# A change to a kernel

A Trainium2 kernel in raw Bass. Each change is traced through the code before it is run; then its result is given, and at the end why.

## The inputs

From the reference program:

~~~python
D_MODEL = 1024
BATCH = 1
SEQ = 512
DEPTH = 2
CHUNK = 64
Q_BLOCK = 128
D_MIX = D_MODEL
N_GROUPS = 4
GROUP_WIDTH = D_MIX // N_GROUPS
HEAD_DIM = 64
GROUP_HEADS = GROUP_WIDTH // HEAD_DIM
MLA_Q_LORA = D_MODEL // 4
MLA_KV_LORA = D_MODEL // 8
MLA_NOPE = HEAD_DIM
MLA_ROPE = HEAD_DIM // 2
MLA_V = HEAD_DIM
ROPE_BASE = 10000.0
DIFF_QK = HEAD_DIM // 2
IDX_HEADS = 8
IDX_DIM = 32
TOPK_MAX = 256
CONV_WIDTH = 3
NUM_BUCKETS = 32
MAX_DISTANCE = 128
N_BIAS_HEADS = 2 * GROUP_HEADS + GROUP_HEADS
NORM_EPS = 1e-6
NEG = -1e30
IN_COLS = sum(w for _, w in IN_SPLITS)
DEPTH_2 = 1
MIX_WIDTH = D_MODEL
N_HEADS = MIX_WIDTH // HEAD_DIM
N_HEADS_B = N_HEADS // 4
N_HEADS_A = N_HEADS - N_HEADS_B
WIDTH_A = N_HEADS_A * HEAD_DIM
WIDTH_B = N_HEADS_B * HEAD_DIM
DILATED_PATTERNS = ((128, 1), (512, 4), (2048, 16))
DIL_BLOCK = 128
MOBA_BLOCK = 256
MOBA_TOPK = 3
MOBA_QCHUNK = 64
N_MEM = 256
CROSS_HEADS = 4
CROSS_HEAD_DIM = D_MODEL // CROSS_HEADS
REL_BUCKETS = 32
def setup_inputs(seed=0):
    out = dict(first_inputs(seed))
    for name, value in second_inputs(seed + 1).items():
        if name != "x":
            out[name + "_2"] = value
    return out
def setup_inputs(seed=0):
    import zlib
    import numpy as np
    out = dict(_drawn_inputs(seed))
    spreads = {}
    factors = {'mla_qa_g': 8.0,
     'mla_kva_g': 7.48,
     'g_out_b_2': 3.321,
     'g_cross_2': 8.0,
     'g_mem_2': 8.0,
     'g_ffn2_2': 3.751}
    for name, (base, spread) in spreads.items():
        noise = np.random.default_rng([zlib.crc32(name.encode()), seed]).standard_normal(out[name].shape)
        drawn = base * np.exp(spread * noise) if base else spread * noise
        out[name] = __import__('jax').numpy.asarray(drawn.astype(out[name].dtype))
    for name, factor in factors.items():
        out[name] = (out[name] * factor).astype(out[name].dtype)
    return out
~~~

## The kernel

This version passes the check below. Parts that the changes do not touch are left out, as marked.

~~~python
from contextlib import ExitStack
import numpy as np
import concourse.bass as bass
from concourse import mybir
P = 128
S = 512
D = 1024
KC = D // P
NT = S // P
NQB = S // P
DEPTH = 2
CHUNK = 64
# ... lines 13 to 16 left out
HD = 64
EPS = 1e-6
NEG = 1e30
TAKEN = -3e38
RING = 4
SLOT = 8 * P
# ... lines 23 to 26 left out
P_NORM, P_QA, P_KVA, P_SUBLN, P_CONV, P_LINIT, P_LCOMP, P_LAM = 0, 8, 10, 11, 12, 18, 19, 20
N_PAR = P_LAM + 4 * 32
G_FFN1, G_MIX, G_OUT, G_CROSS, G_MEM, G_FFN2, G_FINAL, G_FIRST = range(0, 64, 8)
N_GAIN = 64
ARENA = 27304
FW = 640
N_B1, N_B2 = 12, 16
B2_EARLY = 9
F32 = mybir.dt.float32
# ... lines 36 to 43 stand in the diff
TAKE = ("QI0", "QI1", "KR", "KI", "CQ0", "CQ1", "CKV", "BQ0", "BK0", "VT0", "BQ1", "BK1", "VT1", "UK", "UV", "UQ",
        "GT0", "GT1", "GT2", "GT3", "DB0", "VT2", "DB1", "VT3", "SQ0", "SK0", "SQ1", "SK1", "DC0", "DC1",
# ... lines 46 to 51 left out
JOB = {name: n for n, name in enumerate(JOBS)}
# ... lines 53 to 55 left out
TAKE_FROM = [STREAM.index(name) for name in TAKE]
SLOT_OF = {name: i for i, name in enumerate(TAKE)}
# ... lines 58 to 132 left out
IDX_AT = ((0, 0), (0, 4), (1, 0), (1, 4), (2, 0), (2, 4))
LATENT_AT = ((2, 5), (2, 7), (3, 1))
# ... lines 135 to 143 stand in the diff
def step_qb(s):
    return QB_ORDER[s // 2 % 4 if s < B_STEPS else s % 4]
# ... lines 146 to 163 left out
    plan, at = [], 0
# ... lines 165 to 250 left out
def build(nc, x, wstream, params, gains, tab1, tab2, hot1, hot2, rope, ident_in, mem, lines1, lines2, out):
    ctx = ExitStack()
    with ctx:
# ... lines 254 to 261 left out
        def sem(name):
            return ctx.enter_context(nc.semaphore(name))
        def bank(name):
            return ctx.enter_context(nc.psum_tensor(name, [P, S], F32))
        proj = [bank("proj0"), bank("proj1")]
        score = [bank("score0"), bank("score1")]
        turned = [bank("turned0"), bank("turned1")]
        opsum = [bank("o0"), bank("o1")]
        ring = sb("ring", [P, RING, SLOT])
        wlo = over("wlo", "ring", [P, RING, SLOT])
        whi = sb("whi", [P, 2, SLOT])
        xT = sb("xT", [P, KC, S])
# ... lines 274 to 289 left out
        par = sb("par", [P, N_PAR])
        gain = sb("gain", [P, N_GAIN])
# ... lines 292 to 298 left out
        at = [0]
# ... lines 300 to 307 left out
        bias1 = view(N_B1 + 1, S)
# ... lines 309 to 314 left out
        ropes = view(2, S)
        bq_hi, bk_hi = over("bq_hi", "yT", [P, 2, S], 4 * S), over("bk_hi", "yT", [P, 2, S], 6 * S)
        bq_lo, bk_lo, cq_lo, ck_lo = (over(name, "arena", [P, 2, S], at[0] + 2 * S * n)
                                      for n, name in enumerate(("bq_lo", "bk_lo", "cq_lo", "ck_lo")))
# ... lines 319 to 324 stand in the diff
        dU = tmp
        index = view(NQB - 1, S)
# ... lines 327 to 332 left out
        oB = krope
        oBsq = cbias[:, 0:2, :]
# ... lines 335 to 340 stand in the diff
        bias2 = view(N_B2 + 1, S)
        qlo2, klo2 = over("qlo2", "arena", [P, 2, S], at[0]), over("klo2", "arena", [P, 2, S], at[0] + 2 * S)
# ... lines 343 to 353 left out
        cq_hi2, ck_hi2 = over("cq_hi2", "arena", [P, KC, S], at2 + 2 * D), over("ck_hi2", "arena", [P, KC, MEM], (N_B2 + 1) * S)
        cq_lo2, ck_lo2 = over("cq_lo2", "arena", [P, KC, S], at[0] - KC * S), over("ck_lo2", "arena", [P, KC, MEM], at2 + 6 * D)
        at[0] = at2
# ... lines 357 to 361 left out
        wload = [sem(f"wload{s}") for s in range(RING)]
        hi_ready = sem("hi_ready")
        lo_ready, pool_lo_ready = sem("lo_ready"), sem("pool_lo_ready")
        part_done = sem("part_done")
# ... lines 366 to 371 stand in the diff
        bias1_masked, zero2_set, gain2_ready = sem("bias1_masked"), sem("zero2_set"), sem("gain2_ready")
        job_done = sem("job_done")
        job_free = [sem("job_free0"), sem("job_free1")]
# ... lines 375 to 385 left out
        wt_ready = sem("wt_ready")
# ... lines 387 to 399 left out
        v_turned, v_copied = sem("v_turned"), sem("v_copied")
# ... lines 401 to 406 stand in the diff
        rrow_step = sem("rrow_step")
# ... lines 408 to 442 left out
        def wait_out(eng, L, *names):
            for b in range(2):
                last = max((JOB[name] for name in names if bank_of(L, name) == b), default=None)
                if last is not None:
                    eng.wait_ge(job_free[b], uses(L, JOBS[last]) + 1)
        def wait_out2(eng, *jobs):
            for j in jobs:
                eng.wait_ge(job_free[j % 2], j // 2 + 1)
        def slot_used(eng, n):
            for at, j0, parts in ((FFN1_AT, FFN1_JOB, 0), (FFN2_AT, FFN2_JOB, 2 * KC)):
                if at <= n < at + 2 * FC:
                    eng.wait_ge(job_done, j0 + n - at + 1)
                    return
                m = n - at - 2 * FC
                if 0 <= m < 3 * KC:
                    if m % 3 < 2:
                        eng.wait_ge(part_done, parts + m // 3 * 2 + m % 3 + 1)
                    else:
                        eng.wait_ge(job_done, j0 + 2 * FC + m // 3 + 1)
                    return
            name = MIX_TAKE[n - PAIR_AT]
            if name in V_FIRST:
                eng.wait_ge(kv_part, V_FIRST.index(name) + 1)
            else:
# ... lines 467 to 500 stand in the diff
            for L in range(DEPTH):
                for i in range(LAYER_SLOTS):
                    sp.wait_ge(job_done, layer_job(L, JOBS[SLOT_JOB[i]]) + 1)
                    if i == SLOT_OF["UV"]:
# ... lines 505 to 510 stand in the diff
                src = bass.AP(wstream.tensor, block * P * SLOT + u * 4 * P, [[SLOT, P], [P * SLOT, 2], [1, 4 * P]])
                sp.dma_start(ring[:, n % RING, :].rearrange("p (b n) -> p b n", b=2), src).then_inc(wload[n % RING], 16)
            def load2(first, last):
                for n in range(first, last):
                    if n + RING < N_SLOTS:
                        slot_used(sp, n)
                        if is_kv(n + RING, KC):
                            load_v(n + RING)
                        else:
                            load(stream_of(n + RING), n % RING)
            def load_ffn(n0, j0):
                with sp.Fori(0, FC // 2) as i:
                    for s in range(4):
                        sp.wait_ge(job_done, i * 4 + (j0 + s + 1))
                        load(i * 4 + (stream_of(n0) + s + RING), s)
                load2(n0 + 2 * FC, n0 + FFN_SLOTS)
            def load_bias2(heads):
                for h in heads:
                    sp.dma_start(bias2[:, h, :], bass.AP(lines2.tensor, h * FW, [[1, P], [1, S]])).then_inc(bias2_loaded, 16)
            load_bias2(range(B2_EARLY))
            load_ffn(FFN1_AT, FFN1_JOB)
            sp.wait_ge(job_done, FFN1_JOB + FFN_JOBS)
            load_bias2(range(B2_EARLY, N_B2))
            sp.dma_start(memnat, mem.rearrange("(t p) d -> p t d", p=P)).then_inc(mem_loaded, 16)
            load2(PAIR_AT, FFN2_AT)
            load_ffn(FFN2_AT, FFN2_JOB)
            for n in range(8):
                t, half = n // 2, n % 2
                sp.wait_ge(onat_ready[half], t + 1)
                sp.dma_start(out[t * P:(t + 1) * P, half * S:(half + 1) * S], onat[:, t, half * S:(half + 1) * S])\
                    .then_inc(out_saved, 16)
            sp.wait_ge(out_saved, 16 * 8)
        @block.gpsimd
        def _(pool):
# ... lines 545 to 548 left out
            pool.memset(halves[0:HD, 0:1], 1.0).then_inc(ones_set, 1)
            pool.memset(halves[HD:P, 1:2], 1.0).then_inc(ones_set, 1)
            def root(n):
                pool.tensor_tensor(ms[:, 0:n], ms[:, 0:n], mhalf[:, 0:n], ALU.pow).then_inc(root_ready, 1)
            def make_low(s, h, count):
                pool.wait_ge(hi_ready, count)
                return pool.tensor_tensor(rounded(wlo[:, s, :]), ring[:, s, :], whi[:, h, :], ALU.subtract)
# ... lines 556 to 566 left out
                    add_square((n - 1) * KC + c, (n - 1) * (KC - 1) + c, c)
            pool.wait_ge(ones_set, 5)
# ... lines 569 to 580 stand in the diff
                        if on_pool(i):
                            make_low(i % RING, half_of(i), L * LAYER_SPLIT + (split_no(i) + 1)).then_inc(pool_lo_ready, 1)
                def after_low(i):
                    pool.wait_ge(pool_lo_ready, L * POOL_LOWS + (low_no(i) + 1))
                rows = slice(HD, HD + 32)
                prepare_after("QI1")
# ... lines 587 to 592 stand in the diff
                prepare_after("CQ0")
                for name in IDX_JOBS[:3]:
                    prepare_after(name)
                pool.wait_ge(mean_ready, L * 2 + 2)
# ... lines 597 to 602 stand in the diff
                    pool.tensor_tensor(kA[rows, h, :], krope[rows, 0, :], krope[rows, 1, :], ALU.add).then_inc(kA_ready, 1)
                pool.wait_ge(kA_ready, L * 4 + 4)
                def q_rope(h, low):
                    after_low(low)
                    wait_out(pool, L, f"UQ{h}")
                    pool.tensor_tensor(qA[rows, h, :], qA[rows, h, :], ropes[rows, 0, :], ALU.mult).then_inc(rope_step, 1)
                    pool.tensor_tensor(swq[rows, h, :], swq[rows, h, :], ropes[rows, 1, :], ALU.mult).then_inc(rope_step, 1)
# ... lines 610 to 623 left out
                def c_bias(a):
# ... lines 625 to 631 left out
                    pool.tensor_tensor(cbias[:, n % 4, 0:width(qb)], index[:, qb - 1, 0:width(qb)],
                                       rising(bias1[:, 8 + 2 * pair + h, :], width(qb)), ALU.add).then_inc(cbias_ready, 1)
# ... lines 634 to 668 left out
            pool.memset(bias2[:, N_B2, :], 0.0).then_inc(zero2_set, 1)
            def mix_low(name):
                if name in MIX_PREP and on_pool(MIX_PREP[name]):
                    n = MIX_PREP[name]
                    make_low(n % RING, half_of(n), split_no(n) + 1).then_inc(pool_lo_ready, 1)
# ... lines 674 to 698 left out
        @block.tensor
        def _(pe):
# ... lines 701 to 724 stand in the diff
                n = w.shape[1]
                for t in range(blocks):
# ... lines 727 to 740 left out
            def products(b, s, h, blocks, hi, lo, rhs, first=True, last=True, there=None):
                for n, k in enumerate(blocks):
# ... lines 743 to 745 left out
                    for p, (w, v) in enumerate(((whi[:, h, cols], hi), (whi[:, h, cols], lo), (wlo[:, s, cols], hi))):
                        mm = pe.matmul(b, rounded(w), rounded(rhs(v, k)), start=(first and n == 0 and p == 0),
                                       stop=(last and n == len(blocks) - 1 and p == 2))
                return mm
# ... lines 750 to 756 stand in the diff
                        k = X_ORDER[n]
                        cols = slice(k * P, (k + 1) * P)
# ... lines 759 to 762 left out
                    if n == LOW_LAG:
                        pe.wait_ge(lo_ready, 1)
                    if n >= LOW_LAG:
                        k = X_ORDER[n - LOW_LAG]
# ... lines 767 to 772 stand in the diff
                def parts_ready(i):
                    if on_pool(i):
# ... lines 775 to 781 left out
                def in_chunk(name, k, there=None):
# ... lines 783 to 786 left out
                    mm = products(proj[bank_of(L, name)][:, :], i % RING, half_of(i), [k], hhi, hlo, chunk_of,
# ... lines 788 to 793 left out
                def raw_slot(name):
                    i = SLOT_OF[name]
                    pe.wait_ge(wload[i % RING], L * (16 * LAYER_SLOTS // RING) + 16 * (i // RING + 1))
                    return ring[:, i % RING, :]
# ... lines 798 to 804 left out
                        mm = pe.transpose(V_BANK[n][:, t * P:(t + 1) * P], vstage[:, n % 2, t * P:(t + 1) * P], ident[:, :])
                    mm.then_inc(v_turned, 1)
                def turn_w(k):
                    if k == 4:
                        pe.wait_ge(wt_ready, L + 1)
                        for t in range(NT):
                            mm = pe.matmul(opsum[0][:, 8 * t:8 * (t + 1)], wT[:, t * P:(t + 1) * P], ident[0:8, 0:8],
                                           start=True, stop=True)
                        mm.then_inc(wi_turned, 1)
                def spread_there(k):
# ... lines 815 to 818 left out
                if L == 0:
                    first_job(proj[bank_of(L, "QI0")][:, :])
                else:
                    in_job("QI0", h_there)
                in_job("QI1", spread_there)
# ... lines 824 to 835 stand in the diff
                        for i in range(4):
                            h, qb = idx_unit(n + i)
# ... lines 838 to 842 left out
                for n, name in enumerate(IDX_JOBS):
# ... lines 844 to 873 left out
                def up_v(half):
                    w, b = raw_slot("UV"), opsum[1]
                    pe.wait_ge(up_out, L * 4 + 2 + half)
                    for t in range(2):
                        tok = (2 * half + t) * P
# ... lines 879 to 913 left out
                def scores(s):
# ... lines 915 to 938 left out
                    if branch == "A":
                        for b in range(2):
                            hh, q, W = 2 * pair + b, slice(qb * P, (qb + 1) * P), width(qb)
                            pe.matmul(score[b][:, 0:W], qA[0:96, hh, q], kA[0:96, hh, 0:W], start=True, stop=True).then_inc(score_done, 1)
# ... lines 943 to 1007 left out
            def bank2(j):
                pe.wait_ge(job_free[j % 2], j // 2)
                return proj[j % 2]
            def job2(j, n, hi, lo, there=None):
                b = bank2(j)
                pe.wait_ge(pool_lo_ready if on_pool(n) else lo_ready, low_no(n) + 1)
                products(b[:, :], n % RING, half_of(n), range(KC), hi, lo, chunk_of, there=there).then_inc(job_done, 1)
# ... lines 1015 to 1035 left out
            def ffn(j0, n0, norm, r):
                s0 = low_no(n0)
                def up_jobs(i, first=False):
                    for s in range(4):
                        j = j0 + s
                        pe.wait_ge(job_free[j % 2], i * 2 + j // 2)
# ... lines 1042 to 1048 left out
                with pe.Fori(0, 2) as i:
                    for c in range(4):
                        j = j1 + c
                        pe.wait_ge(job_free[j % 2], i * 2 + j // 2)
# ... lines 1053 to 1070 left out
            def kv_chunk(name, k):
# ... lines 1072 to 1084 left out
                else:
                    u, t = n % 2, k // 4
                    kk, tok = 4 * u + k % 4, slice(t * P, (t + 1) * P)
# ... lines 1088 to 1161 left out
            def pv2(s):
# ... lines 1163 to 1169 left out
                for kb in range(qb + 1):
                    for h in range(2):
                        at_v = kb * P + h * HD
# ... lines 1173 to 1277 left out
            for n in range(8):
                t, half = n // 2, n % 2
# ... lines 1280 to 1288 left out
                for c in range(4):
                    if t == 0:
                        pe.wait_ge(xg_ready, 4 * half + c + 1)
                    mm = pe.transpose(final_bank[n][:, c * P:(c + 1) * P], yT[:, 4 * half + c, t * P:(t + 1) * P], ident[:, :])
                mm.then_inc(final_turned, 1)
        @block.scalar
        def _(act):
            for t in range(NT):
                act.dma_start(xnat[:, t, :], x[t * P:(t + 1) * P, :]).then_inc(x_loaded[t], 16)
                if t == 0:
                    act.dma_start(ident[:, :], ident_in).then_inc(ident_loaded, 16)
            def square_x(tok):
# ... lines 1301 to 1314 stand in the diff
                act.activation(sq[:, c % 3, :] if c < KC - 1 else sq_last, xT[:, c, :], ACT.Square).then_inc(sq_ready, 1)
            def high(src, dst, ready, scale=1.0):
                act.activation(rounded(dst), src, ACT.Copy, scale=scale).then_inc(ready, 1)
            def make_high(s, h, half=None):
                if half is None:
                    high(ring[:, s, :], whi[:, h, :], hi_ready)
                elif half == 0:
                    act.activation(rounded(whi[:, h, 0:SLOT // 2]), ring[:, s, 0:SLOT // 2], ACT.Copy)
                else:
                    high(ring[:, s, SLOT // 2:SLOT], whi[:, h, SLOT // 2:SLOT], hi_ready)
            def make_high2(n, half=None):
                if half != 1:
                    act.wait_ge(wload[n % RING], 16 * (n // RING + 1))
                    slot_used(act, half_before(n))
                make_high(n % RING, half_of(n), half)
            def high_h(c, gain_ap):
                high(xT[:, c, :], hhi[:, c, :], hh_ready, gain_ap)
            def copy_R(spreads):
                act.wait_ge(spread_done, spreads)
                act.activation(R[:, :], turned[1][:, :], ACT.Copy).then_inc(R_ready, 1)
            def softmax_exp(n, i, W, total=None):
                act.wait_ge(min_ready, n)
                act.activation(prob[:, i, 0:W], prob[:, i, 0:W], ACT.Exp, bias=negmax[:, i:i + 1], scale=-1.0,
                               accum_out=rowsum[:, i:i + 1] if total is None else total).then_inc(exp_ready, 1)
            def copy_turned(g, W, turns, pvs):
# ... lines 1340 to 1342 left out
                act.activation(pT[:, g % 4, 0:W], turned[g % 2][:, 0:W], ACT.Copy).then_inc(turn_out, 1)
            act.wait_ge(wload[0], 16)
            make_high(0, 0)
            square_x(1)
# ... lines 1347 to 1361 stand in the diff
                    act.wait_ge(sqg_added, L * (KC - 2) + (c - 3))
                act.activation(sqg_of(c), xT[:, c, :], ACT.Square, scale=gain[:, G_FIRST + c:G_FIRST + c + 1])\
                    .then_inc(sqg_ready, 1)
            act.wait_ge(gain_loaded, 16)
            for L in range(DEPTH):
                def take(name):
                    act.wait_ge(job_done, layer_job(L, name) + 1)
                    return proj[bank_of(L, name)]
                def prepare_after(name):
                    for i in PREP.get(name, ()):
                        act.wait_ge(wload[i % RING], L * (16 * LAYER_SLOTS // RING) + 16 * (i // RING + 1))
                        act.wait_ge(job_done, layer_job(L, JOBS[SLOT_JOB[half_before(i)]]) + 1)
                        if i == SLOT_OF["KR"]:
                            at = SLOT_OF["KI"]
                            act.wait_ge(wload[at], L * (16 * LAYER_SLOTS // RING) + 16)
                            act.activation(ring[:, i, :].rearrange("p (k n) -> p k n", n=P)[:, :, 32:64],
                                           ring[:, at, :].rearrange("p (k n) -> p k n", n=P)[:, :, 0:32], ACT.Copy)\
                                .then_inc(kw_ready, 1)
                            act.wait_ge(kw_ready, L + 1)
                        make_high(i % RING, half_of(i))
                if L > 0:
                    act.wait_ge(wload[1], L * (16 * LAYER_SLOTS // RING) + 16)
                    act.wait_ge(job_done, layer_job(L, "QI0"))
                    make_high(1, 1)
                else:
                    act.wait_ge(h_ready, KC)
                    for c in range(4, KC):
                        act.activation(xT[:, c, :], x_bank[c][:, :], ACT.Copy).then_inc(xt_out2, 1)
                copy_R(L * 2 + 1)
                for n, name in enumerate(("QI0", "QI1")):
                    prepare_after(name)
# ... lines 1393 to 1398 stand in the diff
                act.wait_ge(kidx_moved, L * 3 + 3)
                high(kidxT, idx_hi[:, 2, :], idx_hi_ready)
                wait_out(act, L, "KR")
                act.activation(krope[HD:HD + 32, 1, :], krope[HD + 32:P, 1, :], ACT.Copy).then_inc(krope_moved, 1)
                act.wait_ge(wi_turned, L + 1)
                act.activation(widx[:, :, :].rearrange("p t h -> p (t h)"), opsum[0][:, 0:8 * NT], ACT.Copy).then_inc(wi_copied, 1)
# ... lines 1405 to 1433 left out
                def copy_up_q(h):
# ... lines 1435 to 1437 left out
                    act.activation(swq[HD:HD + 32, h, :], src[96:P, :], ACT.Copy, scale=-(96 ** -0.5)).then_inc(job_free[bank_of(L, name)], 1)
                def copy_up_k(pair):
                    act.wait_ge(up_done, L * 4 + (pair + 1))
                    act.activation(kA[0:HD, 2 * pair, :], opsum[1][0:HD, :], ACT.Copy)
                    act.activation(kA[0:HD, 2 * pair + 1, :], opsum[1][HD:P, :], ACT.Copy).then_inc(up_out, 1)
                def copy_up_v(half):
                    act.wait_ge(up_done, L * 4 + (half + 3))
                    act.activation(vA[:, 2 * half:2 * half + 2, :], opsum[1][:, :].rearrange("p (t c) -> p t c", c=256), ACT.Copy)\
                        .then_inc(up_out, 1)
                def gate(n):
# ... lines 1448 to 1450 left out
                    act.activation(tanh[:, n % 2, :], yT[:, n, :], ACT.Tanh, scale=0.5).then_inc(tanh_ready, 1)
# ... lines 1452 to 1469 left out
                for s in range(LAST_STEP):
                    if 2 <= s < FILL_STEPS:
                        for g in step_groups(s - 2):
# ... lines 1473 to 1476 left out
                            act.activation(pT[:, g % 4, 0:W], turned[g % 2][:, 0:W], ACT.Copy).then_inc(turn_out, 1)
# ... lines 1478 to 1511 left out
                act.dma_start(par[:, :], params[L + 1]).then_inc(par_loaded, 16)
# ... lines 1513 to 1524 left out
            act.wait_ge(wload[1], 16 * (FFN1_AT // RING + 1))
# ... lines 1526 to 1528 left out
            def ffn(j0, n0, f, norm):
                def up_jobs(i):
                    for s in range(2):
                        j = j0 + 2 * s
                        prepare_up(i, 2 * s)
                        act.wait_ge(job_free[j % 2], i * 2 + (j // 2 + 1))
                        act.activation(tanh[:, s, :], tmp[:, s, :], ACT.Tanh, scale=0.5).then_inc(tanh_ready, 1)
                        prepare_up(i, 2 * s + 1)
                        act.wait_ge(inner_done, i * 2 + (f * FC + s + 1))
                        act.activation(rounded(inner_hi[:, bass.ds(i * 2 + s, 1), :].rearrange("p a n -> p (a n)")
                                               if not isinstance(i, int) else inner_hi[:, 2 * i + s, :]),
                                       tmp[:, s, :], ACT.Copy).then_inc(inner_split, 1)
                def prepare_up(i, s):
                    act.wait_ge(wload[(s + 2) % RING], i * 16 + 16 * ((n0 + s + 2) // RING + 1))
# ... lines 1543 to 1560 left out
            def kv_copy(n):
# ... lines 1562 to 1568 left out
                act.activation(dst, src, ACT.Copy).then_inc(job_free[j % 2], 1)
            def after_mix(name):
# ... lines 1571 to 1590 left out
                elif what == "MT":
# ... lines 1592 to 1597 left out
                    else:
                        act.wait_ge(job_done, j + 1)
                        act.activation(memT[:, 2 * n:2 * n + 2, :], proj[j % 2][:, :].rearrange("p (a b) -> p a b", b=MEM), ACT.Copy)\
                            .then_inc(job_free[j % 2], 1)
                        wait_out2(act, j)
                    act.activation(memsq[:, 2 * n:2 * n + 2, :], memT[:, 2 * n:2 * n + 2, :], ACT.Square).then_inc(memsq_ready, 1)
                elif what == "VN":
# ... lines 1605 to 1608 left out
                    act.activation(v2[:, n % 2, :], opsum[n % 2][:, :], ACT.Copy).then_inc(v_copied, 1)
# ... lines 1610 to 1687 left out
            for t in range(NT):
                act.wait_ge(final_turned, 2 * t + 1)
                act.activation(onat[:, t, 0:S], final_bank[2 * t][:, :], ACT.Copy, scale=ms[:, t:t + 1]).then_inc(onat_ready[0], 1)
            act.wait_ge(par_loaded, 16 * (DEPTH + 1))
        @block.vector
        def _(dve):
            def make_low(s, h, count):
                dve.wait_ge(hi_ready, count)
                dve.tensor_tensor(rounded(wlo[:, s, :]), ring[:, s, :], whi[:, h, :], ALU.subtract).then_inc(lo_ready, 1)
# ... lines 1697 to 1726 left out
            def residual(j_done, j, c, scale):
                dve.wait_ge(job_done, j_done)
                dve.scalar_tensor_tensor(xT[:, c, :], proj[j % 2][:, :], scale, xT[:, c, :], ALU.mult, ALU.add)\
                    .then_inc(job_free[j % 2], 1)
            def scaled(dst, src, factors, scale=1.0):
                if scale == 1.0:
                    return dve.tensor_tensor(dst, src, factors, ALU.mult)
                return dve.scalar_tensor_tensor(dst, src, scale, factors, ALU.mult, ALU.mult)
            def copy_x(c):
                return dve.tensor_copy(xT[:, c, :], x_bank[c][:, :])
# ... lines 1737 to 1745 stand in the diff
                                         par[:, P_NORM + c:P_NORM + c + 1], hhi[:, c, :],
                                         ALU.mult, ALU.subtract).then_inc(h_ready, 1)
            copy_x(3).then_inc(xt_out, 1)
            dve.wait_ge(xsq_ready, 3)
            dve.wait_ge(xsq2_ready, 1)
            dve.tensor_scalar(ms[:, 0:NT], ms[:, 0:NT], 1.0 / D, EPS, ALU.mult, ALU.add).then_inc(mean_ready, 1)
            copy_x(2).then_inc(xt_out, 1)
            spread_diag(R_NORM, spread[0], range(NT)).then_inc(spread_ready, 1)
            dve.wait_ge(gain_loaded, 16)
            dve.tensor_tensor(gain2[:, :], gain[:, G_FIRST:G_FIRST + KC], gain[:, G_FFN1:G_FFN1 + KC], ALU.mult)\
                .then_inc(gain2_ready, 1)
            for L in range(DEPTH):
# ... lines 1758 to 1764 left out
                def out_of(name, dst, scale=1.0):
                    scaled(dst, take(name)[:, :], R[:, :], scale).then_inc(job_free[bank_of(L, name)], 1)
# ... lines 1767 to 1787 left out
                scaled(krope[HD + 32:P, 1, :], src[HD + 32:P, :], R[HD + 32:P, :]).then_inc(job_free[bank_of(L, "KR")], 1)
# ... lines 1789 to 1804 left out
                for i, name in enumerate(IDX_JOBS):
# ... lines 1806 to 1816 left out
                    if not IDX_OF[i]:
                        dve.wait_ge(idx_added, L * IDX_UNITS + IDX_UNITS)
                        for qb in range(1, NQB):
                            dve.memset(index[0:CHUNK, qb - 1, width(qb) - CHUNK:width(qb)], -NEG).then_inc(topk_step, 1)
# ... lines 1821 to 1829 left out
                dve.tensor_tensor(lam[:, 6:7], par[:, P_SUBLN:P_SUBLN + 1], par[:, P_LCOMP:P_LCOMP + 1], ALU.mult).then_inc(lam_ready, 1)
                dve.wait_ge(lam_ready, L * 3 + 2)
                dve.tensor_tensor(lam[:, 5:6], lam[:, 4:5], par[:, P_LINIT:P_LINIT + 1], ALU.subtract).then_inc(lam_ready, 1)
# ... lines 1833 to 1884 left out
                def o_out(o):
                    branch, pair = "BAC"[o // 2], o % 2
                    dve.wait_ge(pv_done, L * LAYER_GR + 8 * (o + 1))
                    if branch == "B":
                        if pair == 0:
                            dve.wait_ge(kA_ready, L * 4 + 4)
                        dve.tensor_copy(oB[:, pair, :], opsum[pair][:, :]).then_inc(o_free[pair], 1)
                    else:
                        c = pair + 4 * (branch == "C")
                        dve.wait_ge(gate_ready, L * 8 + (c + 1))
                        dve.tensor_tensor(yT[:, c, :], opsum[pair][:, :], yT[:, c, :], ALU.mult).then_inc(o_free[pair], 1)
# ... lines 1896 to 1919 left out
                def subln_mean():
# ... lines 1921 to 1923 left out
                    dve.scalar_tensor_tensor(ms[:, :], src[:, 0:4 * NT], 1.0 / HD, beps, ALU.mult, ALU.add)\
                        .then_inc(job_free[bank_of(L, "SS0")], 1)
                def subln_out(pair):
                    name = f"SR{pair}"
                    dve.scalar_tensor_tensor(oB[:, pair, :], oB[:, pair, :], lam[:, 6:7], take(name)[:, :],
                                             ALU.mult, ALU.mult).then_inc(job_free[bank_of(L, name)], 1)
# ... lines 1930 to 1947 left out
                dve.wait_ge(bias1_masked, 2)
# ... lines 1949 to 1975 left out
                def next_gain():
                    dve.wait_ge(par_loaded, L * 16 + 32)
                    dve.tensor_scalar(last[:, :], par[:, P_LCOMP:P_LCOMP + 1], 0.0, None, ALU.is_equal).then_inc(last_ready, 1)
# ... lines 1979 to 1994 left out
            def ffn(j0, n0, f, next_norm):
                s0 = split_no(n0)
                def up_jobs(i, first=False):
                    for s in range(2):
# ... lines 1999 to 2001 left out
                        scaled(tmp[:, s, :], proj[j % 2][:, :], R[:, :]).then_inc(job_free[j % 2], 1)
# ... lines 2003 to 2013 left out
                        dve.tensor_tensor(tmp[:, s, :], tmp[:, s, :], proj[(j + 1) % 2][:, :], ALU.mult)\
                            .then_inc(job_free[(j + 1) % 2], 1)
                        dve.wait_ge(job_free[(j + 1) % 2], i * 2 + ((j + 1) // 2 + 1))
# ... lines 2017 to 2030 left out
                for t in range(3 * KC):
# ... lines 2032 to 2034 left out
                    if t % 3 == 2:
# ... lines 2036 to 2039 left out
                        if next_norm == N_FINAL:
                            wait_out2(dve, j0 + 2 * FC + c)
                            dve.tensor_scalar(yT[:, c, :], xT[:, c, :], gain_of(G_FINAL)(c), None, ALU.mult).then_inc(xg_ready, 1)
# ... lines 2043 to 2057 left out
            def after_mix(name):
                j, what = MIX_JOB.get(name), name.rstrip("0123456789")
                if what in ("Q", "K", "VT"):
# ... lines 2061 to 2064 left out
                    scaled({"Q": qT2, "K": kT2, "VT": vT2}[what][:, n % 2, :], proj[j % 2][:, :], R[:, :],
                           -(HD ** -0.5) if what == "Q" else 1.0).then_inc(job_free[j % 2], 1)
                if name in MIX_PREP and not on_pool(MIX_PREP[name]):
                    make_low2(MIX_PREP[name])
                if what == "MSUM":
                    dve.wait_ge(third_done, 3)
                    mean_squares(opsum[1], ((0, 0, MEM // P, D),)).then_inc(third_out, 1)
# ... lines 2072 to 2225 left out
    both = _blocks(gu).reshape(2, FC, P, SLOT).transpose(1, 0, 2, 3).reshape(2 * FC, P, SLOT)
    d = _pad(_blocks(down), 3 * SLOT).reshape(KC, P, 3, SLOT).transpose(0, 2, 1, 3).reshape(3 * KC, P, SLOT)
    return [both, d]
def _layer_slots(w_in, w_uq, w_ukv, w_out):
# ... lines 2230 to 2232 left out
    p, at = {}, 0
# ... lines 2234 to 2241 left out
    heads = []
# ... lines 2243 to 2266 left out
def kernel(**inputs):
# ... lines 2268 to 2283 left out
    params = np.zeros((DEPTH + 1, P, N_PAR), np.float32)
    for l in range(DEPTH):
# ... lines 2286 to 2289 left out
        params[l, :, P_SUBLN] = np.tile(a["diff_subln_g"][l], 2)
# ... lines 2291 to 2293 left out
    gains = np.concatenate([_columns(v) for v in (
# ... lines 2295 to 2308 left out
    rope = np.stack([np.concatenate([cos, cos]), np.concatenate([-sin, sin])], axis=1)
# ... lines 2310 to 2319 left out
~~~

## The check

Each version is built for the chip and then run in the instruction-level simulator with its race detector on. The run must end, and the outputs must be finite and agree with the reference within bounds. A version can fail by a data race, a semaphore race, a deadlock, NaN or inf, wrong values, a read of memory that it has not written, or a refusal by the build. The simulator fills memory that was never written with NaN and refuses most reads of bytes that still belong to an earlier tile. The race detector takes semaphore waits and drains, with what follows from them, as order. Queue order serves between TensorE's matmuls and transposes, except in the row-tile case below; on another engine it does not order a compute instruction's write after an earlier compute instruction's read, whatever the distance. It also counts as data races, when nothing orders them, two engines on one PSUM bank and 32-partition quadrant, reads included; two matmuls from different row tiles of one tiling mode into one bank and quadrant; and two Pool instructions in which different Q7 cores both read or both write the same 16 partitions, the cores being counted from each operand's start partition. A wait on an engine's compute instruction covers its earlier compute instructions. Most reads of SBUF or PSUM bytes last written under another tensor's name are refused, padding included.

## Change 1, to the kernel above

~~~diff
--- before.py
+++ after.py
@@ -36,8 +36,9 @@
 F32R = mybir.dt.float32r
 ALU = mybir.AluOpType
 ACT = mybir.ActivationFunctionType
-BIAS_JOB, XT_JOB = 0, 4
-PRE_JOBS = 6
+PRE_JOBS = 0
+WARM = 13
+X_ORDER = (1, 0, 2, 3, 4, 5, 6, 7)
 STREAM = ("QI0", "QI1", "KI", "KR", "CQ0", "CQ1", "CKV", "BQ0", "BQ1", "BK0", "BK1", "SQ0", "SQ1", "SK0", "SK1",
           "VT0", "VT1", "VT2", "VT3", "GT0", "GT1", "GT2", "GT3", "UQ", "UK", "UV", "GT4", "GT5", "GT6", "GT7",
           "DB0", "DB1", "DC0", "DC1", "DH0", "DH1") + tuple(f"OUT{c}" for c in range(KC))
@@ -135,9 +136,7 @@
 IDX_OF = [[4 * m + g for m, (job, k) in enumerate(IDX_AT) if job == i for g in range(4)] for i in range(len(IDX_JOBS))]
 LAYER_SM, LAYER_GR, LAYER_PAIRS = 64, 48, 6
 SUM_CHUNK, SPREAD_CHUNK = 5, 3
-LOW_LAG = 2
-WARM = 9
-X_ORDER = (1, 0, 2, 3, 4, 5, 6, 7)
+LOW_LAG = 4
 STEPS, B_STEPS, C_STEP = 32, 16, 24
 FILL_STEPS = STEPS + 2
 QB_ORDER = (0, 3, 1, 2)
@@ -319,6 +318,7 @@
         cq_hi, ck_hi = over("cq_hi", "arena", [P, 2, S], at[0]), over("ck_hi", "arena", [P, 2, S], at[0] + 2 * S)
         bqT, bkT, cqT, ckT = view(2, S), view(2, S), view(2, S), view(2, S)
         cqn, ckvn = cqT, ckT[:, 0, :]
+        at_v = at[0]
         vA, vBC = view(NT, 4 * HD), view(NT, 8 * HD)
         dBC = view(4, S)
         dB, dC = dBC[:, 0:2, :], dBC[:, 2:4, :]
@@ -335,6 +335,7 @@
         wT = pT[0:8, 1, :]
         at[0] = 0
         xnat = view(NT, D)
+        at[0] = at_v
         linebuf, hotbuf, tabbuf = view(2, FW), view(2, FW), view(2, 16)
         at[0] = 0
         yhi2 = over("yhi2", "arena", [P, KC, S], at[0])
@@ -366,6 +367,8 @@
         x_loaded = [sem(f"x_loaded{t}") for t in range(NT)]
         ident_loaded, gain_loaded, par_loaded = sem("ident_loaded"), sem("gain_loaded"), sem("par_loaded")
         xsq_ready, xsq2_ready, xt_done, xt_out, xt_out2 = sem("xsq_ready"), sem("xsq2_ready"), sem("xt_done"), sem("xt_out"), sem("xt_out2")
+        x0_out, x1_out, rope_loaded = sem("x0_out"), sem("x1_out"), sem("rope_loaded")
+        bias_done, bias_out = sem("bias_done"), sem("bias_out")
         tab_loaded = [sem("tab1_loaded"), sem("tab2_loaded")]
         ones_set, line_saved = sem("ones_set"), sem("line_saved")
         bias1_loaded, bias2_loaded, mem_loaded = sem("bias1_loaded"), sem("bias2_loaded"), sem("mem_loaded")
@@ -401,6 +404,7 @@
         idx_bank = (score[0], score[1], opsum[0], opsum[1])
         V_BANK = (opsum[1], opsum[1], opsum[0], opsum[1])
         x_bank = (proj[0], proj[1], turned[0], turned[1], score[0], score[1], opsum[0], opsum[1])
+        bias_bank = (score[0], score[1], opsum[0], opsum[1])
         score_done = sem("score_done")
         min_ready, exp_ready = sem("min_ready"), sem("exp_ready")
         rrow_ready, scaled_ready = sem("rrow_ready"), sem("scaled_ready")
@@ -467,34 +471,32 @@
                 eng.wait_ge(job_done, MIX_JOB[name] + 1)
         final_bank = [proj[FINAL_JOB % 2], proj[1 - FINAL_JOB % 2], score[0], score[1], opsum[0], opsum[1], turned[1],
                       proj[FINAL_JOB % 2]]
-        def x_turned(eng, c):
-            if c < 2:
-                eng.wait_ge(job_done, XT_JOB + c + 1)
-            else:
-                eng.wait_ge(xt_done, c - 1)
         block = ctx.enter_context(nc.Block())
         @block.sync
         def _(sp):
+            sp.dma_start(par[:, :], params[0]).then_inc(par_loaded, 16)
+            sp.dma_start(ring[:, 0, :], wstream[TAKE_FROM[0]]).then_inc(wload[0], 16)
+            sp.wait_ge(x_loaded[2], 16)
+            sp.dma_start(ring[:, 1, :], wstream[TAKE_FROM[1]]).then_inc(wload[1], 16)
+            sp.dma_start(gain[:, :], gains).then_inc(gain_loaded, 16)
             for n, (tab, hot, heads) in enumerate(((tab1, hot1, N_B1), (tab2, hot2, N_B2))):
                 sp.dma_start(tabbuf[0:34, n, 0:heads], tab).then_inc(tab_loaded[n], 16)
                 sp.dma_start(hotbuf[0:32, n, :], hot[0:32, :]).then_inc(tab_loaded[n], 16)
                 sp.dma_start(hotbuf[32:34, n, :], hot[32:34, :]).then_inc(tab_loaded[n], 16)
-            sp.dma_start(par[:, :], params[0]).then_inc(par_loaded, 16)
-            sp.dma_start(ring[:, 0, :], wstream[TAKE_FROM[0]]).then_inc(wload[0], 16)
-            sp.dma_start(gain[:, :], gains).then_inc(gain_loaded, 16)
-            for s in range(1, RING):
-                sp.wait_ge(x_loaded[min(s + 1, NT - 1)], 16)
+            for s in range(2, RING):
                 sp.dma_start(ring[:, s, :], wstream[TAKE_FROM[s]]).then_inc(wload[s], 16)
-            for n, (heads, lines) in enumerate(((N_B1, lines1), (N_B2, lines2))):
-                wait_out2(sp, BIAS_JOB + 2 * n, BIAS_JOB + 2 * n + 1)
-                sp.dma_start(lines, linebuf[0:heads, n, :]).then_inc(line_saved, 16)
-            sp.wait_ge(line_saved, 32)
-            sp.wait_ge(xt_done, KC - 2)
-            sp.wait_ge(xsq_ready, 3)
-            sp.wait_ge(xsq2_ready, 1)
-            for h in range(N_B1):
-                sp.dma_start(bias1[:, h, :], bass.AP(lines1.tensor, h * FW, [[1, P], [1, S]])).then_inc(bias1_loaded, 16)
-            sp.dma_start(ropes[HD:HD + 32, :, :], rope).then_inc(bias1_loaded, 16)
+            sp.dma_start(ropes[HD:HD + 32, :, :], rope).then_inc(rope_loaded, 16)
+            def save_lines():
+                sp.wait_ge(bias_out, 4)
+                for n, (heads, lines) in enumerate(((N_B1, lines1), (N_B2, lines2))):
+                    sp.dma_start(lines, linebuf[0:heads, n, :]).then_inc(line_saved, 16)
+                sp.wait_ge(line_saved, 32)
+                sp.wait_ge(xt_done, KC)
+                sp.wait_ge(xsq_ready, 3)
+                sp.wait_ge(xsq2_ready, 1)
+            def load_bias1(heads):
+                for h in heads:
+                    sp.dma_start(bias1[:, h, :], bass.AP(lines1.tensor, h * FW, [[1, P], [1, S]])).then_inc(bias1_loaded, 16)
             def load(n, s):
                 src = wstream[n] if isinstance(n, int) else wstream[bass.ds(n, 1)].rearrange("a p n -> p (a n)")
                 sp.dma_start(ring[:, s, :], src).then_inc(wload[s], 16)
@@ -505,6 +507,10 @@
                         sp.wait_ge(up_done, L * 4 + 4)
                     to = L * LAYER_SLOTS + i + RING
                     load(to - to % LAYER_SLOTS + TAKE_FROM[to % LAYER_SLOTS] if to < FFN1_AT else to, i % RING)
+                    if L == 0 and i == 3:
+                        save_lines()
+                    if L == 0 and 4 <= i <= 5:
+                        load_bias1(range((i - 4) * N_B1 // 2, (i - 3) * N_B1 // 2))
             def load_v(n):
                 u, block = (stream_of(n) - PAIR_AT - 4 * KC) % 2, stream_of(n) // 2 * 2
                 assert (PAIR_AT + 4 * KC) % 2 == 0
@@ -569,12 +575,11 @@
             for s in range(2):
                 make_low(s, s, s + 1).then_inc(lo_ready, 1)
             norm_root(0)
-            pool.wait_ge(job_done, PRE_JOBS)
-            pool.memset(bias1[:, N_B1, :], 0.0).then_inc(bias1_masked, 1)
-            pool.wait_ge(bias1_loaded, 16 * (N_B1 + 1))
-            pool.wait_ge(bias1_masked, 1)
-            pool.memset(bias1[0:CHUNK, :, 0:CHUNK], NEG).then_inc(bias1_masked, 1)
-            pool.wait_ge(bias1_masked, 2)
+            def mask_bias1():
+                pool.memset(bias1[:, N_B1, :], 0.0).then_inc(bias1_masked, 1)
+                pool.wait_ge(bias1_loaded, 16 * N_B1)
+                pool.wait_ge(bias1_masked, 1)
+                pool.memset(bias1[0:CHUNK, :, 0:CHUNK], NEG).then_inc(bias1_masked, 1)
             def layer(L):
                 def prepare_after(name):
                     for i in PREP.get(name, ()):
@@ -587,6 +592,7 @@
                 prepare_after("KR")
                 after_low(SLOT_OF["CQ1"])
                 pool.wait_ge(krope_moved, L + 1)
+                pool.wait_ge(rope_loaded, 16)
                 for n in range(2):
                     pool.tensor_tensor(krope[rows, n, :], krope[rows, n, :], ropes[rows, n, :], ALU.mult).then_inc(krope_step, 1)
                 pool.wait_ge(krope_step, L * 2 + 2)
@@ -597,6 +603,8 @@
                 root(2 * NT)
                 prepare_after(IDX_JOBS[3])
                 prepare_after("VT0")
+                if L == 0:
+                    mask_bias1()
                 after_low(SLOT_OF["BK1"])
                 pool.wait_ge(relu_ready, L * IDX_UNITS + IDX_UNITS)
                 for h in range(4):
@@ -701,24 +709,13 @@
             pe.wait_ge(ones_set, 1)
             for _ in range(WARM):
                 pe.matmul(turned[0][:, 0:P], ones[:, :], ones[:, :], start=True, stop=True)
-            for n, heads in enumerate((N_B1, N_B2)):
-                pe.wait_ge(tab_loaded[n], 48)
-                for half in range(2):
-                    j = BIAS_JOB + 2 * n + half
-                    if j >= 2:
-                        pe.wait_ge(job_free[j % 2], j // 2)
-                    pe.matmul(proj[j % 2][0:heads, 0:FW // 2], tabbuf[0:34, n, 0:heads],
-                              hotbuf[0:34, n, half * (FW // 2):(half + 1) * (FW // 2)], start=True, stop=True)\
-                        .then_inc(job_done, 1)
             pe.wait_ge(ident_loaded, 16)
             for tok in range(NT):
                 pe.wait_ge(x_loaded[tok], 16)
-                for c in range(KC) if tok == NT - 1 else (2, 3, 4, 5, 6, 7, 0, 1):
-                    if tok == 0 and c < 2:
-                        pe.wait_ge(job_free[c], XT_JOB // 2)
+                for c in range(KC):
                     mm = pe.transpose(x_bank[c][:, tok * P:(tok + 1) * P], xnat[:, tok, c * P:(c + 1) * P], ident[:, :])
                     if tok == NT - 1:
-                        mm.then_inc(job_done if c < 2 else xt_done, 1)
+                        mm.then_inc(xt_done, 1)
             pe.wait_ge(ones_set, 5)
             def add_squares(to, col, chunk, first=False, blocks=NT, weights=None):
                 w = ones[:, 0:1] if weights is None else weights
@@ -750,7 +747,7 @@
             def chunk_of(v, k):
                 return v[:, k, :]
             def first_job(b):
-                pe.wait_ge(job_free[0], XT_JOB // 2 + 1)
+                pe.wait_ge(x0_out, 1)
                 pe.wait_ge(hi_ready, 1)
                 for n in range(KC + LOW_LAG):
                     if n < KC:
@@ -767,6 +764,14 @@
                         mm = pe.matmul(b, rounded(wlo[:, 0, k * P:(k + 1) * P]), rounded(hhi[:, k, :]), start=False,
                                        stop=(n == KC + LOW_LAG - 1))
                 mm.then_inc(job_done, 1)
+                pe.wait_ge(x1_out, 1)
+            def bias_lines():
+                for n, heads in enumerate((N_B1, N_B2)):
+                    pe.wait_ge(tab_loaded[n], 48)
+                    for half in range(2):
+                        pe.matmul(bias_bank[2 * n + half][0:heads, 0:FW // 2], tabbuf[0:34, n, 0:heads],
+                                  hotbuf[0:34, n, half * (FW // 2):(half + 1) * (FW // 2)], start=True, stop=True)\
+                            .then_inc(bias_done, 1)
             for L in range(DEPTH):
                 def bank_free(name):
                     pe.wait_ge(job_free[bank_of(L, name)], uses(L, name))
@@ -824,12 +829,15 @@
                 if L == 0:
                     pe.wait_ge(xt_out, 2)
                     pe.wait_ge(xt_out2, 4)
+                    bias_lines()
                 in_job("KR")
                 in_job("CQ0", turn_w)
                 def idx_quad(n):
                     if n == 0:
                         pe.wait_ge(idx_lo_ready, L * 3 + 3)
                         pe.wait_ge(wi_copied, L + 1)
+                        if L == 0:
+                            pe.wait_ge(bias_out, 4)
                     else:
                         pe.wait_ge(relu_ready, L * IDX_UNITS + n)
                     for p, (q, k) in enumerate(((idx_hi, idx_hi), (idx_hi, idx_lo), (idx_lo, idx_hi))):
@@ -1301,14 +1309,7 @@
                 act.wait_ge(x_loaded[tok], 16)
                 to = (prob, pT)[tok // 2][:, tok % 2 * 2:tok % 2 * 2 + 2, :].rearrange("p a b -> p (a b)")
                 act.activation(to, xnat[:, tok, :], ACT.Square, accum_out=ms[:, tok:tok + 1]).then_inc(xsq_ready, 1)
-            for n, heads in enumerate((N_B1, N_B2)):
-                for half in range(2):
-                    j = BIAS_JOB + 2 * n + half
-                    act.wait_ge(job_done, j + 1)
-                    act.activation(linebuf[0:heads, n, half * (FW // 2):(half + 1) * (FW // 2)],
-                                   proj[j % 2][0:heads, 0:FW // 2], ACT.Copy, scale=-1.0).then_inc(job_free[j % 2], 1)
-                if n == 0:
-                    square_x(0)
+            square_x(0)
             def square(n, c):
                 if 3 <= c < KC - 1:
                     act.wait_ge(sq_added, (n - 1) * (KC - 1) + max(1, c - 3))
@@ -1347,15 +1348,15 @@
             act.wait_ge(par_loaded, 16)
             for n, c in enumerate(X_ORDER):
                 if c == 0:
-                    act.wait_ge(job_free[0], XT_JOB // 2 + 1)
+                    act.wait_ge(x0_out, 1)
                 else:
-                    x_turned(act, c)
+                    act.wait_ge(xt_done, c + 1)
                 high(xT[:, 0, :] if c == 0 else x_bank[c][:, :], hhi[:, c, :], hh_ready, par[:, P_NORM + c:P_NORM + c + 1])
                 if n == 5:
                     act.wait_ge(wload[1], 16)
                     make_high(1, 1)
             act.wait_ge(h_ready, 1)
-            act.activation(xT[:, 1, :], x_bank[1][:, :], ACT.Copy).then_inc(job_free[1], 1)
+            act.activation(xT[:, 1, :], x_bank[1][:, :], ACT.Copy).then_inc(x1_out, 1)
             square_x(3)
             def square_first(L, c):
                 if c >= 4:
@@ -1393,6 +1394,12 @@
                     wait_out(act, L, name)
                     high(qidxT[:, n, :], idx_hi[:, n, :], idx_hi_ready)
                 prepare_after("KR")
+                if L == 0:
+                    for n, heads in enumerate((N_B1, N_B2)):
+                        for half in range(2):
+                            act.wait_ge(bias_done, 2 * n + half + 1)
+                            act.activation(linebuf[0:heads, n, half * (FW // 2):(half + 1) * (FW // 2)],
+                                           bias_bank[2 * n + half][0:heads, 0:FW // 2], ACT.Copy, scale=-1.0).then_inc(bias_out, 1)
                 act.wait_ge(kidx_out, L + 1)
                 for r in (0, 64, 96):
                     act.activation(kidxT[r:r + 32, :], kidxT[32:64, :], ACT.Copy).then_inc(kidx_moved, 1)
@@ -1737,9 +1744,9 @@
             dve.wait_ge(x_loaded[2], 16)
             dve.tensor_tensor_reduce(pT[:, 0:2, :].rearrange("p a b -> p (a b)"), xnat[:, 2, :], xnat[:, 2, :],
                                      1.0, 0.0, ALU.mult, ALU.add, ms[:, 2:3]).then_inc(xsq2_ready, 1)
-            x_turned(dve, 0)
-            copy_x(0).then_inc(job_free[0], 1)
-            dve.wait_ge(job_free[0], XT_JOB // 2 + 1)
+            dve.wait_ge(xt_done, 1)
+            copy_x(0).then_inc(x0_out, 1)
+            dve.wait_ge(x0_out, 1)
             for n, c in enumerate(X_ORDER):
                 dve.wait_ge(hh_ready, n + 1)
                 dve.scalar_tensor_tensor(rounded(hlo[:, c, :]), xT[:, 0, :] if c == 0 else x_bank[c][:, :],
~~~

### Trace

1. Hunks in order.
- Constants: `BIAS_JOB`, `XT_JOB` go, `PRE_JOBS` 6→0, `WARM` 9→13, `LOW_LAG` 2→4, `X_ORDER` moved.
- Arena: `at_v` marks the start of `vA`; `linebuf, hotbuf, tabbuf` move there from behind `xnat`.
- New semaphores `x0_out, x1_out, rope_loaded, bias_done, bias_out`; `bias_bank` = score0, score1, opsum0, opsum1.
- SP: `par`, ring 0 and 1, `gain`, tables, ring 2 and 3 and `ropes` go first; lines are saved after slot 3, `bias1` is loaded after slots 4 and 5.
- Pool: `mask_bias1` moves into layer 0 after `prepare_after("VT0")`; a `rope_loaded` wait is added.
- PE: bias matmuls leave the prologue and become `bias_lines()` after QI1; `xt_done` counts all eight turned chunks; `first_job` waits `x0_out` and ends on `x1_out`; `idx_quad(0)` waits `bias_out` 4.
- ACT: bias copies move behind `prepare_after("KR")`; the copy of chunk 1 increments `x1_out`.
- DVE: the copy of chunk 0 increments `x0_out`.

2. Job counting. Formerly 4 bias jobs and 2 turn jobs gave `job_done` 6 and `job_free` 3 per bank. All six go, so `PRE_JOBS = 0` matches, and 6 to 0 keeps bank parity. The helpers `uses` and `layer_job` are left out. QI1 on proj[1] waits `job_free[1]` ≥ 0, which orders nothing; `pe.wait_ge(x1_out, 1)` closing `first_job` takes its place.

3. proj[0] and proj[1] as x banks. Readers of proj[0]: only the DVE `copy_x(0).then_inc(x0_out, 1)`, since ACT and DVE read `xT[:, 0, :]` for c == 0. `first_job` waits it. Readers of proj[1]: ACT `high`, the DVE hlo (first in `X_ORDER`, so `h_ready` 1) and the ACT copy after `act.wait_ge(h_ready, 1)`. `x1_out` follows all three.

4. `xt_done`. PE increments it for c = 0..7 in order on the last token; matmuls complete in program order, as the Trainium skill's TensorE page says. ACT waits c + 1: for c = 1 two, for c = 7 eight. DVE waits 1 for chunk 0 and `hh_ready` for the rest. These counts agree.

5. Arena. `linebuf` 1280 + `hotbuf` 1280 + `tabbuf` 32 = 2592 floats, inside `vA` (1024) + `vBC` (2048) = 3072. `xnat` spans 0 to 4096; `at_v` lies past `bias1` (6656), `ropes` (1024) and four views of 1024, thus at 11776 or above. No overlap with `xnat`, and the early `ropes` DMA at 6656 or above misses `xnat` too.

6. Can `vA` or `vBC` be overwritten while the lines are being saved? UV is TAKE index 14, loaded at i = 10; VT0 is index 9, loaded at i = 5. Both SP loads come after `save_lines()` at i = 3, which waits `line_saved` 32. The V writes depend on those loads through `wload`, so the old contents are finished with.

7. `bias1` over `xnat`. SP waits `xt_done` 8, `xsq_ready` 3 (tokens 0, 1, 3) and `xsq2_ready` 1 (token 2) before any `load_bias1`. All readers of `xnat` are covered. The ranges are 0..5 at i = 4 and 6..11 at i = 5, giving 12 × 16 = 192, the count Pool waits.

8. Removed `pool.wait_ge(bias1_masked, 2)`: does a Pool read of `bias1` in `c_bias` follow the Pool memset unordered? After `mask_bias1` come four `kA` adds and `pool.wait_ge(kA_ready, L * 4 + 4)`; a wait on a later Pool instruction covers the memset. Row 12 begins at 6144 past the base of `bias1`, beyond `xnat`, so the first memset needs no wait on it. DVE keeps `bias1_masked` 2.

9. Deadlock? SP at i = 3 waits `bias_out` 4; ACT gives it after `prepare_after("KR")` and `bias_done` 4; PE gives that before KR from `tab_loaded`, `xt_out`, `xt_out2`. Slots up to 7 are loaded before `save_lines()`, and Pool's `after_low(SLOT_OF["CQ1"])` behind KR points to slot 5, loaded at i = 1. No cycle is visible.

10. Bias banks on entry. score0, score1, opsum0 and opsum1 are x banks 4 to 7. ACT waits `h_ready` 8 before its copies, so DVE has read them, and PE waits `xt_out2` 4 before `bias_lines()`. Entry is ordered.

11. Bias banks on exit. The ACT copies read score0, score1, opsum0 (rows 0..15, columns 0..319) and opsum1. The next PE writer of the score banks is `idx_quad(0)`, which waits `bias_out` 4. But is it the next writer of opsum0? Right after `bias_lines()` come `in_job("KR")` and `in_job("CQ0", turn_w)`. At k == 4, `turn_w` waits `wt_ready` L + 1 and writes `opsum[0][:, 8 * t:8 * (t + 1)]`, columns 0..31 on 128 partitions. Its printed lines carry no `bias_out` wait; that wait stands only in `idx_quad`, later on PE.

12. Can `wt_ready` imply the ACT copy? Its increment is left out. ACT's stretch from the QI loop to the `wi_turned` wait is printed and has no such increment, and Pool's corresponding stretch has none. The producer is therefore apparently DVE, taking `wT` from the KR result. The ACT increments behind the bias copies are `kidx_moved`, the third `idx_hi_ready`, `krope_moved` and `wi_copied`; nothing printed makes the `wT` write wait for one of them, though the DVE lines cannot be inspected. `wi_copied` itself comes after `turn_w`.

13. Other PE waits between: bank_free for CQ0 concerns proj[1], freed by QI1's output. CQ0's halves are slot 4, prepared before CQ0 and apparently before the bias copies. Neither waits for bias job 2. ACT first makes a whole ring slot high, then copies score0, score1 and only then opsum0, while DVE and PE go on with KR and CQ0 chunks 0..3. So PE may write opsum0 while ACT reads the same bank and quadrant, columns 0..31 included. The Trainium skill's PSUM page makes such a pair a collision even at different addresses. In the old version the bias products lived in the proj banks under `job_free`, so `turn_w` had no such partner.

14. Remaining: `ropes` readers on Pool follow `rope_loaded`; `par` and `gain` keep their own waits; ring 2 and 3 losing the `x_loaded[3]` wait only changes pacing, as `ring` overlies no x buffer. opsum1 is not written by `turn_w`.

15. Weighing. Banks, counts and arena lifetimes close except one: ACT's bias copy of opsum0 against PE's `turn_w`, ordered by no printed wait. The race detector should report that pair first; the remaining doubt is the unprinted producer of `wt_ready`. The forecast is a data race on a PSUM bank.

Verdict before the run: it fails with a data race (chance of passing: 19 in 100).

### Result

The version failed with a data race.

~~~text
PsumBankConflict: PSUM bank conflict (core 0): PE WRITE(o0) and the earlier Activation READ(o0) both use PSUM bank 6, partitions 0-31, and nothing orders them: the earlier instruction is Activation instruction #33 and engine PE is only synchronized with Activation instructions through #28.
Prior Instruction I-8923 : ACT Activation wait:S[bias_done]>=3 out=[dt.float32@arena_set+19104:[[27304, 16], [1, 320]]] in=[dt.float32@o0_set:[[512, 16], [1, 320]], 0, -1, 0] func=ActivationFunctionType.Copy  update:S[bias_out]++1
Current Instruction I-1336 :  PE Matmult wait:S[wt_ready]>=1 out=[dt.float32@o0_set:[[512, 128], [1, 8]]] in=[dt.float32@ident_set:[[128, 8], [1, 8]], dt.float32@pT_set+512:[[2048, 8], [1, 128]]] start_tensor_calc=True stop_tensor_calc=True tile_size=(32, 128) tile_position=(0, 0) 
~~~

## Trying a fix

Steps 11 to 13 already found this fault. The Activation READ(o0) that waits `bias_done` >= 3 is the third bias copy, #33; the PE write waits `wt_ready` >= 1, thus `turn_w` in layer 0, with Activation covered only through #28. `turn_w` must also wait for `bias_out`; `idx_quad(0)` does so too late.

~~~diff
--- before.py
+++ after.py
@@ -813,4 +813,6 @@
                     if k == 4:
                         pe.wait_ge(wt_ready, L + 1)
+                        if L == 0:
+                            pe.wait_ge(bias_out, 4)
                         for t in range(NT):
                             mm = pe.matmul(opsum[0][:, 8 * t:8 * (t + 1)], wT[:, t * P:(t + 1) * P], ident[0:8, 0:8],
~~~

A `bias_out` count of 4 means that all four copies have finished, so `turn_w` and every later PE write find score0, score1, opsum0 and opsum1 released. All four `bias_done` increments precede KR on PE. A deadlock would need `prepare_after("KR")` on ACT to wait for CQ0, which its name makes unlikely. The main risk is a second ordering fault, hidden in left-out lines, in the moved arena buffers or `bias1` loads. Chance of passing: 77 in 100.

The patched version passed the check.

The run confirms that the wait in `turn_w` orders the pair and closes no cycle; the patched version was not run on a chip. The patch cures the fault and keeps the whole change. A count of 3 would have covered `opsum[0]`; 4 also holds `turn_w` for the `opsum[1]` copy, giving up that overlap, and leaves the `bias_out` wait in `idx_quad` redundant. The forecast's doubt about `prepare_after("KR")` rested on left-out lines.

## Why change 1 failed

The deciding rule, one PSUM bank and quadrant for two engines with nothing between them, is in the message, and the Trainium skill's PSUM page agrees: a TensorE write overlapping a ScalarE read raises `PSUM_COLLISION` and can spoil the read. Before the change `turn_w` was the same, but the earlier ACT read of that bank, as an x bank, was covered by `pe.wait_ge(xt_out2, 4)`. On a chip the run would be harmed whenever the two overlap in time; that is not run.

The trace in hindsight. The verdict was right. Step 11 found the pair and step 13 traced how PE could reach `turn_w` before the ACT copy ended. Steps 12 and 13 rested partly on left-out lines: the producer of `wt_ready`, and what `prepare_after("KR")` and CQ0's preparation do. The message settles the main doubt, since the `wt_ready` wait did not order the copy before the write. The patched version keeps every move in the change, so the counts and arena lifetimes closed in steps 2 to 8, the wait chain of step 9 and the entry order of step 10 hold in the simulator, step 9 with the earlier wait on PE added. The producer of `wt_ready` remains unnamed.

To carry over. When a product moves to another PSUM bank, list every later writer of that bank in engine order and check that the wait for the copy-out stands before the first of them, small side matmuls such as `turn_w` included.
